# A change to a kernel

A Trainium2 kernel in Tile for eight cores. Each change is traced through the code before it is run; then its result is given, and at the end why.

## The inputs

From the reference program:

~~~python
D_MODEL = 1024
BATCH = 1
SEQ = 256
DEPTH = 2
ATTN_HEADS = 8
ATTN_HEAD_DIM = 64
ATTN_WIDTH = ATTN_HEADS * ATTN_HEAD_DIM
POOL_WINDOWS = (2, 4, 8, 16)
POOL_GROUPS = len(POOL_WINDOWS)
POOL_GROUP_DIM = 64
POOL_WIDTH = POOL_GROUPS * POOL_GROUP_DIM
SSM_GROUPS = 16
SSM_GROUP_DIM = 16
SSM_STATE = 64
SSM_WIDTH = SSM_GROUPS * SSM_GROUP_DIM
MIX_WIDTH = ATTN_WIDTH + POOL_WIDTH + SSM_WIDTH
Q_BLOCK = 128
Q_OFF = 0
K_OFF = Q_OFF + ATTN_WIDTH
V_OFF = K_OFF + ATTN_WIDTH
F_OFF = V_OFF + ATTN_WIDTH
P_OFF = F_OFF + ATTN_HEADS
S_OFF = P_OFF + POOL_WIDTH
N_IN = S_OFF + SSM_WIDTH
FFN_DIM = 2816
N_EXPERTS = 8
TOP_K = 2
EXPERT_DIM = 3584
N_DENSE = (DEPTH + 1) // 2
N_MOE = DEPTH // 2
RMS_EPS = 1e-6
DT_MIN = 1e-3
DT_MAX = 1e-1
NEG_INF = -1e30
kernel_name = "hybrid_fox_pool_s5_moe_trunk"
~~~

The reference program's inputs, by name, type and shape, before any split over the cores:

~~~text
x: bfloat16 [1, 256, 1024]
norm_mix_pre: bfloat16 [2, 1024]
norm_mix_post: bfloat16 [2, 1024]
norm_ffn_pre: bfloat16 [2, 1024]
norm_ffn_post: bfloat16 [2, 1024]
w_in: bfloat16 [2, 1024, 2056]
b_forget: bfloat16 [2, 8]
pool_w: bfloat16 [2, 4, 64, 64]
pool_scale: bfloat16 [2, 256]
ssm_a_re: bfloat16 [2, 16, 64]
ssm_a_im: bfloat16 [2, 16, 64]
ssm_b_re: bfloat16 [2, 16, 64, 16]
ssm_b_im: bfloat16 [2, 16, 64, 16]
ssm_c_re: bfloat16 [2, 16, 16, 64]
ssm_c_im: bfloat16 [2, 16, 16, 64]
ssm_d: bfloat16 [2, 16, 16]
ssm_log_dt: bfloat16 [2, 16]
ssm_w_glu: bfloat16 [2, 256, 256]
ssm_b_glu: bfloat16 [2, 256]
branch_norm_attn: bfloat16 [2, 512]
branch_norm_pool: bfloat16 [2, 256]
branch_norm_ssm: bfloat16 [2, 256]
w_out: bfloat16 [2, 1024, 1024]
ffn_w_gate: bfloat16 [1, 1024, 2816]
ffn_w_up: bfloat16 [1, 1024, 2816]
ffn_w_down: bfloat16 [1, 2816, 1024]
moe_router: bfloat16 [1, 1024, 8]
moe_w_gate: bfloat16 [1, 8, 1024, 3584]
moe_w_up: bfloat16 [1, 8, 1024, 3584]
moe_w_down: bfloat16 [1, 8, 3584, 1024]
~~~

## The kernel

This version passes the check below. Parts that the changes do not touch are left out, as marked.

~~~python
from contextlib import ExitStack
import ml_dtypes
import numpy as np
import concourse.bass as bass
from concourse import mybir
from concourse.kernels.custom_comms.mesh import tile_mesh_allgather_device, tile_mesh_alltoall_device
BF = mybir.dt.bfloat16
F16 = mybir.dt.float16
F32 = mybir.dt.float32
ACT = mybir.ActivationFunctionType
ALU = mybir.AluOpType
AX = mybir.AxisListType
GROUPS = [list(range(8))]
EIGHT = ("core_a", "core_b", "hbm")
EPS = 1e-6
MAGIC = 12582912.0
ET = mybir.EngineType
LNEXP = "natural_log_exp_and_others"
SYNC = mybir.DependencyInfo(mybir.DependencyClass.Sync, mybir.DependencyReason.DATA)
def input_shard_spec():
    return {
        "x": (None, EIGHT, None),
        "b_forget": (None, EIGHT),
        "pool_scale": (None, EIGHT),
        "ssm_a_re": (None, EIGHT, None),
        "ssm_a_im": (None, EIGHT, None),
        "ssm_b_re": (None, EIGHT, None, None),
        "ssm_b_im": (None, EIGHT, None, None),
        "ssm_c_re": (None, EIGHT, None, None),
        "ssm_c_im": (None, EIGHT, None, None),
        "ssm_d": (None, EIGHT, None),
        "ssm_log_dt": (None, EIGHT),
        "ffn_w_gate": (None, None, EIGHT),
        "ffn_w_up": (None, None, EIGHT),
        "ffn_w_down": (None, EIGHT, None),
        "moe_w_gate": (None, EIGHT, None, None),
        "moe_w_up": (None, EIGHT, None, None),
        "moe_w_down": (None, EIGHT, None, None),
    }
def _const_bf16():
    p = np.arange(128)
    ident = np.eye(128)
    tri = (p[:, None] <= p[None, :]).astype(np.float64)
    mask = np.where(p[None, :] <= p[:, None], 0.0, -1e30)
    branch = np.where(p < 64, 0, np.where(p < 96, 1, 2))
    width = np.where(p < 64, 512.0, 256.0)
    bones = (branch[:, None] == branch[None, :]) / width[None, :]
    ones = np.ones((128, 128))
    return np.concatenate([ident, tri, ones, mask, bones, ones / 1024.0], axis=1).astype(ml_dtypes.bfloat16)
def _pool_tables():
    t = np.arange(256)
    out = []
    for w in (2, 4, 8, 16):
        cnt = np.minimum(t + 1.0, w)
        a = ((t[None, :] <= t[:, None]) & (t[None, :] > t[:, None] - w)) / cnt[:, None] - np.eye(256)
        at = a.T
        out.append(np.concatenate([at[:128, :], at[128:, 128:]], axis=1))
    return np.concatenate(out, axis=0).astype(np.float16)
def _core_tables():
    out = np.zeros((8, 128, 16), np.float32)
    for e in range(8):
        out[e, :, e] = 1.0
        out[e, :, 8:8 + e] = 1.0
    return out.reshape(8 * 128, 16)
def kernel(tc, ins, outs):
    nc = tc.nc
# ... lines 67 to 70 left out
    ci_d = nc.inline_tensor(
        np.concatenate([np.eye(128), np.broadcast_to(np.arange(264), (128, 264))], axis=1).astype(np.float32), name="cf32"
    )
    pid = nc.partition_id()
    with (
        tc.sbuf_pool(name="wts", bufs=1) as wp,
        tc.sbuf_pool(name="const", bufs=1) as cp,
        tc.sbuf_pool(name="act", bufs=1) as ap,
        tc.psum_pool(name="psum", bufs=1) as pp,
        tc.manual_schedule(engines={ET.PE, ET.Activation, ET.DVE, ET.SP, ET.Pool}),
    ):
        def psA():
            return pp.tile([128, 512], F32, tag="pa", bufs=4, name="pa")
        def psD():
            return pp.tile([128, 512], F32, tag="pd", bufs=4, name="pd")
        def zero_banks(tag):
            banks = [pp.tile([128, 512], F32, tag=tag, bufs=4, name="zb") for _ in range(4)]
            for t in banks:
                nc.vector.memset(t[:], 0.0)
            return banks
        class Carve:
            def __init__(self):
                self.t, self.off = ap.tile([128, 2944], F32, tag="S", name="scr"), 0
            def __call__(self, n, dtype):
                w = n if dtype == F32 else (n + 1) // 2
                w = (w + 7) // 8 * 8
                a = self.t[:, self.off:self.off + w]
                self.off += w
                assert self.off <= 2944, self.off
                return a if dtype == F32 else a.bitcast(dtype)
        in_flight = []
        def bulk(dst, src):
            d = nc.sync.dma_start(out=dst, in_=src)
            if len(in_flight) >= 4:
                tc.add_manual_dep(d.ins, in_flight[-4].ins.name, SYNC, reason="few bulk loads in flight")
            in_flight.append(d)
        def load_win(l, start):
            w = wp.tile([128, 8, 512], BF, tag="win", name="win")
            src = ins["w_in"][l].rearrange("(k p) n -> p k n", p=128)
            start(w[:, :, 264:296], src[:, :, bass.ds(pid * 32 + 1800, 32)])
            start(w[:, :, 256:257], src[:, :, bass.ds(pid + 1536, 1)])
            for dst, off in ((128, pid * 64 + 1024), (192, (pid // 2) * 64 + 1544), (0, pid * 64), (64, pid * 64 + 512)):
                start(w[:, :, dst:dst + 64], src[:, :, bass.ds(off, 64)])
            return w
        def load_wout(l):
            w = wp.tile([128, 8, 1024], BF, tag="wout", name="wout")
            src = ins["w_out"][l]
            for lo, hi, p0, p1 in ((0, 512, 0, 64), (512, 768, 64, 96), (768, 1024, 96, 128)):
                rows = src[lo:hi, :].rearrange("(r p) n -> p r n", p=p1 - p0)
                for h in range(4):
                    bulk(w[p0:p1, 2 * h:2 * h + 2, :], rows[:, 2 * h:2 * h + 2, :])
            return w
        def load_gu(c):
            pair = []
            for key in ("moe_w_gate", "moe_w_up"):
                w = wp.tile([128, 8, 512], BF, tag=f"{key}{c}", name=f"w{c}")
                src = ins[key][0, 0].rearrange("(k p) n -> p k n", p=128)
                for h in range(4):
                    bulk(w[:, 2 * h:2 * h + 2, :], src[:, 2 * h:2 * h + 2, 512 * c:512 * (c + 1)])
                pair.append(w)
            wgu.append(pair)
        wd_src = ins["moe_w_down"][0, 0].rearrange("(k p) n -> p k n", p=128)
        def load_wd(k0, n, tag):
            w = wp.tile([128, n, 1024], BF, tag=tag, name="wd")
            for k in range(n):
                bulk(w[:, k, :], wd_src[:, k0 + k, :])
            return [w[:, k] for k in range(n)]
        C0 = Carve()
        hall0 = ap.tile([128, 8, 256], F16, tag="h4", bufs=2, name="hall")
        first = ExitStack()
        cc0 = first.enter_context(tc.collective(replica_groups=GROUPS, shared_outs=[hall0[:]], sems=1))
        xraw = C0(1024, BF)[0:32, :]
        nc.sync.dma_start(out=xraw, in_=ins["x"][0])
        cb = cp.tile([128, 768], BF, name="cb")
        nc.scalar.dma_start(out=cb[:], in_=cb_d[:, :])
        prow = cp.tile([128, 128], BF, name="prow")
        nc.vector.memset(prow[:], 0.0)
        nc.scalar.dma_start(out=prow[0:16, :], in_=ins["norm_mix_pre"].rearrange("l (k p) -> (l k) p", p=128))
        sp = cp.tile([128, 2, 4], BF, name="sp")
        for n, key in enumerate(("ssm_a_re", "ssm_a_im")):
            nc.gpsimd.dma_start(out=sp[:, :, n:n + 1], in_=ins[key].rearrange("l g (p o) -> (g p) l o", o=1))
        for g in range(2):
            nc.gpsimd.dma_start(out=sp[64 * g:64 * g + 64, :, 2:3], in_=ins["ssm_log_dt"][:, g:g + 1].partition_broadcast(64))
        nc.gpsimd.dma_start(out=sp[:, :, 3:4], in_=ins["b_forget"][:, :].partition_broadcast(128))
        win = load_win(0, lambda d, s: nc.sync.dma_start(out=d, in_=s))
        ci = cp.tile([128, 392], F32, name="ci")
        nc.scalar.dma_start(out=ci[:], in_=ci_d[:, :])
        identb, tri256, maskb = cb[:, 0:128], cb[:, 128:384], cb[:, 384:512]
        bones, ones1k = cb[:, 512:640], cb[:, 640:768]
        onesb = cb[:, 256:384]
        identf, iota, iota1 = ci[:, 0:128], ci[:, 128:384], ci[:, 129:385]
        idh = cp.tile([128, 128], F16, name="idh")
        identh = idh[:]
        tab = wp.tile([128, 4096], F32, tag="tab", name="tab")
        wglu = tab[:, 0:2048].bitcast(BF).rearrange("p (l r n) -> p l r n", l=2, r=8)
        tab_at = [2048]
        def intab(n, dtype):
            w = n if dtype == F32 else n // 2
            a = tab[:, tab_at[0]:tab_at[0] + w]
            tab_at[0] += (w + 7) // 8 * 8
            assert tab_at[0] <= 4096
            return a if dtype == F32 else a.bitcast(dtype)
        braw = intab(128, BF).rearrange("p (l n h) -> p l n h", l=2, n=2)
        craw = intab(512, BF)[0:32].rearrange("p (l n h) -> p l n h", l=2, n=2)
        nc.vector.memset(braw, 0.0)
        nc.vector.memset(craw, 0.0)
        for n, sfx in enumerate(("re", "im")):
            for g in range(2):
# ... lines 179 to 182 left out
                nc.sync.dma_start(
                    out=craw[16 * g:16 * g + 16, :, n, 64 * g:64 * g + 64],
                    in_=ins["ssm_c_" + sfx][:, g].rearrange("l h p -> h l p"),
                )
        core = cp.tile([128, 16], F32, name="core")
        nc.sync.dma_start(out=core[:], in_=ce_d[bass.ds(pid * 128, 128), :])
        sd = cp.tile([128, 4], BF, name="sd")
        nc.sync.dma_start(out=sd[0:32, 0:2].unsqueeze(2), in_=ins["ssm_d"].rearrange("l g (h o) -> (g h) l o", o=1))
        nc.sync.dma_start(out=sd[64:96, 2:4].unsqueeze(2), in_=ins["pool_scale"].rearrange("l (p o) -> p l o", o=1))
        apool = intab(384, F16)
        nc.sync.dma_start(out=apool, in_=cp_d[bass.ds((pid // 2) * 128, 128), :])
        pw = cp.tile([64, 2, 32], BF, name="pw")
        for l in range(2):
            nc.sync.dma_start(
                out=pw[:, l, :],
                in_=ins["pool_w"][l].rearrange("g c d -> (g c) d")[bass.ds((pid // 2) * 64, 64), bass.ds((pid % 2) * 32, 32)],
            )
        for n, key in ((1, "norm_mix_post"), (2, "norm_ffn_pre"), (3, "norm_ffn_post")):
            nc.sync.dma_start(out=prow[n * 16:(n + 1) * 16, :], in_=ins[key].rearrange("l (k p) -> (l k) p", p=128))
        for l in range(2):
            nc.sync.dma_start(out=wglu[96:128, l], in_=ins["ssm_w_glu"][l].rearrange("(r p) n -> p r n", p=32))
        for key, off, w in (("branch_norm_attn", 0, 64), ("branch_norm_pool", 64, 32), ("branch_norm_ssm", 96, 32)):
            nc.sync.dma_start(out=prow[64:80, off:off + w], in_=ins[key].rearrange("l (r p) -> (l r) p", p=w))
        bglu = intab(512, BF)[96:97].rearrange("p (l n) -> p l n", l=2)
        nc.sync.dma_start(out=bglu, in_=ins["ssm_b_glu"][:, :].unsqueeze(0))
        router = cp.tile([128, 8, 9], BF, name="router")
        nc.sync.dma_start(out=router[:, :, 0:8], in_=ins["moe_router"][0].rearrange("(k p) e -> p k e", p=128))
        nc.sync.dma_start(
            out=router[:, :, 8:9], in_=ins["moe_router"][0].rearrange("(k p) e -> p k e", p=128)[:, :, bass.ds(pid, 1)]
        )
        wout = load_wout(0)
        ffn = wp.tile([128, 8704], BF, tag="ffnw", name="ffn")
        ffg = ffn[:, 0:2816].rearrange("p (k n) -> p k n", k=8)
        ffu = ffn[:, 2816:5632].rearrange("p (k n) -> p k n", k=8)
        ffd = ffn[:, 5632:8704].rearrange("p (k n) -> p k n", k=3)
        for dst, key in ((ffg, "ffn_w_gate"), (ffu, "ffn_w_up")):
            src = ins[key][0].rearrange("(k p) n -> p k n", p=128)
            for h in range(4):
                bulk(dst[:, 2 * h:2 * h + 2, :], src[:, 2 * h:2 * h + 2, :])
        for k in range(2):
            bulk(ffd[:, k, :], ins["ffn_w_down"][0, 128 * k:128 * k + 128])
        bulk(ffd[0:96, 2, :], ins["ffn_w_down"][0, 256:352])
        wgu = []
        for c in range(2):
            load_gu(c)
        xT = ap.tile([128, 8, 32], F32, name="xT")
        for k in range(8):
            if k % 4 == 0:
                pt = pp.tile([128, 4, 32], BF, tag="pa", bufs=4, name="ptx")
            nc.tensor.transpose(pt[:, k % 4, :], xraw[:, 128 * k:128 * (k + 1)], identb[0:32, 0:32])
            if k % 4 == 3:
                nc.vector.tensor_copy(out=xT[:, k - 3:k + 1, :], in_=pt[:])
        epst = cp.tile([128, 1], F32, name="epst")
        nc.vector.memset(epst[:], EPS)
        par = cp.tile([128, 128], F32, name="par")
        def load_par(lo, hi):
            ptp = pp.tile([128, 128], BF, tag="pa", bufs=4, name="ptp")
            nc.tensor.transpose(ptp[:, 0:hi - lo], prow[lo:hi, :], identb[lo:hi, lo:hi])
            nc.vector.tensor_copy(out=par[:, lo:hi], in_=ptp[:, 0:hi - lo])
        def gvec(n, l):
            return par[:, n * 16 + l * 8:n * 16 + l * 8 + 8]
        nc.scalar.preload_act_table_set(LNEXP)
        load_par(0, 16)
        def over_t(v):
            return v.unsqueeze(2).to_broadcast([v.shape[0], 8, 32])
        def over_k(v):
            return v.unsqueeze(1).to_broadcast([v.shape[0], 8, 32])
        def rstd_of(src3, lhsT):
            sq = ap.tile([128, 8, 32], BF, tag="sq", bufs=2, name="sq")
            nc.scalar.activation(out=sq[:], in_=src3, func=ACT.Square)
            ss = psA()
            for k in range(8):
                nc.tensor.matmul(ss[:, 0:32], lhsT, sq[:, k, :], start=(k == 0), stop=(k == 7))
            r = ap.tile([128, 32], F32, tag="rstd", bufs=2, name="rstd")
            nc.scalar.activation(out=r[:], in_=ss[:, 0:32], func=ACT.Ln, bias=epst[:, 0:1])
            nc.scalar.activation(out=r[:], in_=r[:], func=ACT.Exp, scale=-0.5)
            return r
        def scaled(src3, g, r, dtype, name):
            t = ap.tile([128, 8, 32], F32, tag="xg", bufs=1, name="xg")
            nc.vector.tensor_tensor(out=t[:], in0=src3, in1=over_t(g), op=ALU.mult)
            o = ap.tile([128, 8, 32], dtype, tag=name, bufs=1, name=name)
            nc.vector.tensor_tensor(out=o[:], in0=t[:], in1=over_k(r[:]), op=ALU.mult)
            return o
        def prenorm_gather(n, l):
            r = rstd_of(xT[:], ones1k)
            h = scaled(xT[:], gvec(n, l), r, F16, "hown")
            hall = ap.tile([128, 8, 256], F16, tag="h4", bufs=2, name="hall")
            tile_mesh_allgather_device(
                tc, hall[:].rearrange("p k (r t) -> p k r t", r=8), h[:], "R p k t -> S p k R t", replica_groups=GROUPS
            )
            return hall[:]
        def postnorm_add(f3, n, l, dst=None):
            r = rstd_of(f3, ones1k)
            t = scaled(f3, gvec(n, l), r, F32, "mf")
            nc.vector.tensor_tensor(out=xT[:] if dst is None else dst, in0=xT[:], in1=t[:], op=ALU.add)
# ... lines 278 to 283 left out
        hT = hall0[:]
        TT = nc.vector.tensor_tensor
        spf = cp.tile([128, 2, 4], F32, name="spf")
        nc.vector.tensor_copy(out=spf[:], in_=sp[:])
        cs = intab(1024, F16).rearrange("p (l n t) -> p l n t", l=2, n=2)
        sv = cp.tile([128, 2, 16], F32, name="sv")
        def col(i, n=1):
            return sv[:, :, i:i + n]
        def ts(out, in0, a, b, op0, op1, eng=nc.vector):
            eng.tensor_scalar(out=out, in0=in0, scalar1=a, scalar2=b, op0=op0, op1=op1)
        are, aim = spf[:, :, 0:1], spf[:, :, 1:2]
        nc.scalar.activation(out=col(0), in_=spf[:, :, 2:3], func=ACT.Exp)
        TT(out=col(1), in0=are, in1=col(0), op=ALU.mult)
        TT(out=col(2), in0=aim, in1=col(0), op=ALU.mult)
# ... lines 298 to 300 left out
        TT(out=col(2), in0=col(2), in1=col(4), op=ALU.subtract)
        ts(col(11), col(2), 0.25, 0.0, ALU.add, ALU.add)
        ts(col(12), col(11), MAGIC, MAGIC, ALU.add, ALU.subtract)
        TT(out=col(11), in0=col(11), in1=col(12), op=ALU.subtract)
# ... lines 305 to 307 left out
        def turns(l, eng):
            for n, shift in ((0, 0.25), (1, 0.0)):
                ts(ph[l][:, n, :], iota, sv[:, l, 2:3], shift, ALU.mult, ALU.add, eng)
            ts(rn[l], ph[l], MAGIC, MAGIC, ALU.add, ALU.subtract, eng)
            eng.tensor_tensor(out=ph[l], in0=ph[l], in1=rn[l], op=ALU.subtract)
# ... lines 313 to 335 left out
        def scaled_c(l):
            ptc = pp.tile([128, 2, 32], BF, tag="pd", bufs=4, name="ptc")
            for n in range(2):
                nc.tensor.transpose(ptc[:, n, :], craw[:, l, n, :], identb[0:32, 0:32])
            cr, cim = sv[:, l, 8:9], sv[:, l, 9:10]
            tmp = ctmp[:, l]
            for n in range(2):
                ts(tmp[:, n, :], ptc[:, 1 - n, :], cim, 0.0, ALU.mult, ALU.add)
            nc.vector.scalar_tensor_tensor(out=cT[:, l, 0, :], in0=ptc[:, 0, :], scalar=cr, in1=tmp[:, 0, :], op0=ALU.mult, op1=ALU.subtract)
            nc.vector.scalar_tensor_tensor(out=cT[:, l, 1, :], in0=ptc[:, 1, :], scalar=cr, in1=tmp[:, 1, :], op0=ALU.mult, op1=ALU.add)
            ts(cT[:, l, 2, :], cT[:, l, 1, :], -1.0, 0.0, ALU.mult, ALU.add)
            ts(cT[:, l, 1, :], cT[:, l, 0, :], -1.0, 0.0, ALU.mult, ALU.add)
# ... lines 348 to 350 left out
        dd = cp.tile([32, 2, 32], BF, name="dd")
        sdf = cp.tile([128, 4], F32, name="sdf")
        for l in range(2):
            ptb = pp.tile([32, 2, 128], BF, tag="pa", bufs=4, name="ptb")
# ... lines 355 to 358 left out
        def params_rest():
            nc.vector.tensor_copy(out=sdf[0:32, 0:2], in_=sd[0:32, 0:2])
            nc.vector.tensor_copy(out=sdf[64:96, 2:4], in_=sd[64:96, 2:4])
            for l in range(2):
                ts(dd[:, l, :], identb[0:32, 0:32], sdf[0:32, l:l + 1], 0.0, ALU.mult, ALU.add)
        def mixer(l, hT, win, wout):
            def tok(k, b):
                return hT[:, k, 128 * b:128 * (b + 1)]
            C = Carve()
            mine = ap.tile([128, 256], F16, tag="mine", name="mine")
# ... lines 369 to 386 left out
            z = ap.tile([128, 2], F32, tag="z", name="z")
            za = ap.tile([128, 2], F32, tag="za", name="za")
# ... lines 389 to 399 left out
            zs = ap.tile([128, 2, 2], F32, tag="zs", name="zs")
            zh = ap.tile([128, 2], F16, tag="zh", name="zh")
# ... lines 402 to 430 left out
            def two(n):
                return cs[:, l, n, :].unsqueeze(1).to_broadcast([128, 2, 256])
            pr = C(384, F16)
            st = ap.tile([128, 6], F32, tag="st", name="st")
            dg = C(256, F16).rearrange("p (b n) -> p b n", b=2)
            spans = ((0, 128), (128, 256))
            def rowmax(b):
                lo, n = spans[b]
                nc.vector.tensor_reduce(out=st[:, b:b + 1], in_=p_s[b][:, 0:n], axis=AX.X, op=ALU.max, negate=True)
            def soft(b):
                lo, n = spans[b]
                nc.scalar.activation(
                    out=pr[:, lo:lo + n], in_=p_s[b][:, 0:n], func=ACT.Exp, bias=st[:, b:b + 1], accum_out=st[:, 2 + b:3 + b]
                )
            def diag(b):
                nc.vector.reciprocal(out=st[:, 4 + b:5 + b], in_=st[:, 2 + b:3 + b])
                ts(dg[:, b, :], identb, st[:, 4 + b:5 + b], 0.0, ALU.mult, ALU.add)
# ... lines 448 to 493 left out
            mix = ap.tile([128, 8, 32], F16, tag="mix", name="mix")
# ... lines 495 to 508 left out
            mf = ap.tile([128, 8, 32], F32, tag="mf", name="mf")
            nc.vector.tensor_copy(out=mf[0:96], in_=mix[0:96])
            gz = ap.tile([128, 8, 32], F32, tag="gz", name="gz")[96:128]
# ... lines 512 to 523 left out
        def exchange_sum(part):
            rec = ap.tile([128, 8, 256], F16, tag="h4", bufs=2, name="rec")
# ... lines 526 to 545 left out
        hT = prenorm_gather(2, 0)
        nc.scalar.preload_act_table_set("silu_and_others")
        hid = Carve()(768, F16).rearrange("p (m t) -> p m t", m=3)
        for m, w in enumerate((128, 128, 96)):
            p_a, p_b = psA(), psA()
            for k in range(8):
                nc.tensor.matmul(p_a[0:w, 0:256], ffg[:, k, 128 * m:128 * m + w], hT[:, k, :], start=(k == 0), stop=(k == 7))
            for k in range(8):
                nc.tensor.matmul(p_b[0:w, 0:256], ffu[:, k, 128 * m:128 * m + w], hT[:, k, :], start=(k == 0), stop=(k == 7))
            sg = ap.tile([128, 256], F32, tag="sg", bufs=2, name="sg")
            nc.scalar.activation(out=sg[0:w], in_=p_a[0:w, 0:256], func=ACT.Silu)
            nc.vector.tensor_tensor(out=hid[0:w, m, :], in0=sg[0:w], in1=p_b[0:w, 0:256], op=ALU.mult)
        nc.scalar.preload_act_table_set(LNEXP)
        part = ap.tile([128, 8, 8, 32], F16, tag="h4", bufs=2, name="part")
        for m in range(8):
            p_c = psD()
            for k, w in enumerate((128, 128, 96)):
                nc.tensor.matmul(p_c[:, 0:256], ffd[0:w, k, 128 * m:128 * (m + 1)], hid[0:w, k, :], start=(k == 0), stop=(k == 2))
            src = p_c[:, 0:256].rearrange("p (s t) -> p s t", s=8)
            if m % 2 == 0:
                nc.scalar.activation(out=part[:, :, m, :], in_=src, func=ACT.Copy)
            else:
                nc.vector.tensor_copy(out=part[:, :, m, :], in_=src)
        wd = load_wd(0, 8, "ffnw")
        postnorm_add(exchange_sum(part), 3, 0)
        hT = prenorm_gather(0, 1)
        mixer(1, hT, win1, wout1)
        wd += load_wd(8, 8, "wout")
        wd += load_wd(16, 8, "tab")
        wd += load_wd(24, 4, "win")
        hT = prenorm_gather(2, 1)
        gu = zero_banks("pa")
        htok = ap.tile([128, 2, 1024], F16, tag="h4", bufs=2, name="htok")
        p_l = psD()
        for b in range(2):
            for k in range(8):
                nc.tensor.matmul(p_l[:, 9 * b:9 * b + 9], hT[:, k, 128 * b:128 * (b + 1)], router[:, k, :], start=(k == 0), stop=(k == 7))
        lg = ap.tile([128, 2, 9], F32, tag="lg", name="lg")
        nc.vector.tensor_copy(out=lg[:], in_=p_l[:, 0:18].rearrange("p (b e) -> p b e", b=2))
        for b in range(2):
            for h in range(2):
                p_h = pp.tile([128, 4, 128], F16, tag="pd", bufs=4, name="p_h")
                for k in range(4):
                    nc.tensor.transpose(p_h[:, k, :], hT[:, 4 * h + k, 128 * b:128 * (b + 1)], identh)
                nc.scalar.activation(
                    out=htok[:, b, 512 * h:512 * (h + 1)].rearrange("p (k n) -> p k n", k=4), in_=p_h[:], func=ACT.Copy
                )
        top = ap.tile([128, 2, 8], F32, tag="top", name="top")
        tmp = ap.tile([128, 2, 8], F32, tag="tmp", name="tmp")
        ge = ap.tile([128, 2, 8], F32, tag="ge", name="ge")
        rt = ap.tile([128, 2, 6], F32, tag="rt", name="rt")
        def s(i):
            return rt[:, :, i:i + 1]
        l8 = lg[:, :, 0:8]
        le = lg[:, :, 8:9]
        le8 = le.to_broadcast([128, 2, 8])
        TT(out=tmp[:], in0=l8, in1=le8, op=ALU.is_equal)
        TT(out=ge[:], in0=l8, in1=le8, op=ALU.is_gt)
        TT(out=tmp[:], in0=tmp[:], in1=core[:, 8:16].unsqueeze(1).to_broadcast([128, 2, 8]), op=ALU.mult)
        nc.vector.max(out=top[:, 0, :], in_=lg[:, 0, 0:8])
        TT(out=tmp[:], in0=tmp[:], in1=ge[:], op=ALU.add)
        nc.vector.max(out=top[:, 1, :], in_=lg[:, 1, 0:8])
        nc.vector.tensor_reduce(out=rt[:, :, 1], in_=tmp[:], axis=AX.X, op=ALU.add)
        TT(out=s(2), in0=le, in1=top[:, :, 0:1], op=ALU.subtract)
        selh = ap.tile([128, 2], F16, tag="selh", name="selh")
        ts(selh[:], rt[:, :, 1], 1.5, 0.0, ALU.is_lt, ALU.add)
        TT(out=s(3), in0=top[:, :, 1:2], in1=top[:, :, 0:1], op=ALU.subtract)
        p_p = psD()
        for b in range(2):
            nc.tensor.matmul(p_p[:, 2:3], onesb, selh[:, b:b + 1], start=(b == 0), stop=(b == 1))
        for b in range(2):
            nc.tensor.matmul(p_p[:, b:b + 1], tri256[:, 0:128], selh[:, b:b + 1], start=True, stop=(b == 0))
            if b == 1:
                nc.tensor.matmul(p_p[:, 1:2], onesb, selh[:, 0:1], start=False, stop=True)
        nc.scalar.activation(out=rt[:, :, 2:4], in_=rt[:, :, 2:4], func=ACT.Exp)
        off = ap.tile([128, 2], F32, tag="off", name="off")
        ts(off[:], selh[:], -1000.0, 1000.0, ALU.mult, ALU.add)
        pos = ap.tile([128, 2], F32, tag="pos", name="pos")
        cnt = ap.tile([128, 1], mybir.dt.int32, tag="cnt", name="cnt")
        TT(out=pos[:], in0=p_p[:, 0:2], in1=off[:], op=ALU.add)
        sel = ap.tile([128, 2, 256], F16, tag="sel", name="sel")
        ts(cnt[:], p_p[:, 2:3], 1.0, 0.0, ALU.max, ALU.add)
        for b in range(2):
            ts(sel[:, b, :], iota1, pos[:, b:b + 1], 0.0, ALU.is_equal, ALU.add)
        n_sel = nc.values_load(cnt[0:1, 0:1], engines=[ET.PE], min_val=1, max_val=256)
        nreg = nc.tensor.shape_register(0)
        nc.tensor.move_shape([nreg], [[(1, n_sel)]])
        nc.scalar.preload_act_table_set("silu_and_others")
        def mm_n(o, lhsT, rhs, start, stop):
            nc.tensor.matmul(o.shape_from_register(nreg), lhsT, rhs.shape_from_register(nreg), start=start, stop=stop)
        S = Carve()
        hs = S(2048, BF).rearrange("p (k c) -> p k c", k=8)
        hid0 = S(1024, BF).rearrange("p (m c) -> p m c", m=4)
        y = S(2048, F16).rearrange("p (m c) -> p m c", m=8)
        sgT = S(512, F16).rearrange("p (j t) -> p j t", j=2)
        for q in range(4):
            p_h = psD()
            for k in range(2):
                for b in range(2):
                    nc.tensor.matmul(
                        p_h[:, 256 * k:256 * (k + 1)],
                        htok[:, b, 128 * (2 * q + k):128 * (2 * q + k + 1)],
                        sel[:, b, :],
                        start=(b == 0),
                        stop=(b == 1),
                    )
            (nc.vector.tensor_copy if q % 2 else nc.scalar.copy)(
                out=hs[:, 2 * q:2 * q + 2, :], in_=p_h[:].rearrange("p (k c) -> p k c", k=2)
            )
        def gate_up(m, hid):
            cw, mo = wgu[m // 4], 128 * (m % 4)
            p_a = gu[m % 4]
            for g in range(2):
                for k in range(8):
                    mm_n(p_a[:, 256 * g:256 * (g + 1)], cw[g][:, k, mo:mo + 128], hs[:, k, :], k == 0, k == 7)
            sg = ap.tile([128, 256], F32, tag="sg", bufs=2, name="sg")
            nc.scalar.activation(out=sg[:], in_=p_a[:, 0:256], func=ACT.Silu)
            TT(out=hid, in0=sg[:], in1=p_a[:, 256:512], op=ALU.mult)
        hid = []
        for m in range(4):
            hid.append(hid0[:, m, :])
            gate_up(m, hid[m])
        ts(s(3), s(3), 1.0, 0.0, ALU.add, ALU.add)
        nc.vector.reciprocal(out=s(3), in_=s(3))
        TT(out=s(2), in0=s(2), in1=s(3), op=ALU.mult)
        selg = ap.tile([128, 2, 256], F16, tag="selg", name="selg")
        for b in range(2):
            ts(selg[:, b, :], sel[:, b, :], rt[:, b, 2:3], 0.0, ALU.mult, ALU.add)
        p_g = pp.tile([128, 2, 256], F16, tag="pd", bufs=4, name="p_g")
        hid1 = wp.tile([128, 16, 256], BF, tag="moe_w_gate0", name="hid1")
        hid2 = wp.tile([128, 8, 256], BF, tag="moe_w_up0", name="hid2")
        for m in range(4, 28):
            hid.append(hid1[:, m - 4, :] if m < 20 else hid2[:, m - 20, :])
            gate_up(m, hid[m])
            if m == 5:
                for j in range(2):
                    for b in range(2):
                        nc.tensor.transpose(p_g[:, j, 128 * b:128 * (b + 1)], selg[:, b, 128 * j:128 * (j + 1)], identh)
                nc.vector.tensor_copy(out=sgT, in_=p_g[:])
                dn = zero_banks("pd")
        yT = wp.tile([128, 2, 1024], F16, tag="moe_w_gate1", name="yT")
        part = ap.tile([128, 8, 8, 32], F16, tag="h4", bufs=2, name="part")
        def turn(m0):
            pt = pp.tile([128, 2, 256], F16, tag="pa", bufs=4, name="pt")
            for j in range(2):
                for m in range(2):
                    nc.tensor.transpose(pt[:, j, 128 * m:128 * (m + 1)], y[:, m0 + m, 128 * j:128 * (j + 1)], identh)
            nc.vector.tensor_copy(out=yT[:, :, 128 * m0:128 * m0 + 256], in_=pt[:])
        def scatter(m0):
            p_c = psA()
            for m in range(2):
                for j in range(2):
                    nc.tensor.matmul(
                        p_c[:, 256 * m:256 * (m + 1)], yT[:, j, 128 * (m0 + m):128 * (m0 + m + 1)], sgT[:, j, :], start=(j == 0), stop=(j == 1)
                    )
            nc.scalar.activation(
                out=part[:, :, m0:m0 + 2, :].rearrange("p s m t -> p m s t"),
                in_=p_c[:].rearrange("p (m s t) -> p m s t", m=2, s=8),
                func=ACT.Copy,
            )
        for m in range(8):
            o = dn[m // 2][:, 256 * (m % 2):256 * (m % 2) + 256]
            for k in range(28):
                mm_n(o, wd[k][:, 128 * m:128 * (m + 1)], hid[k], k == 0, k == 27)
            (nc.vector.tensor_copy if m % 2 else nc.scalar.copy)(out=y[:, m, :], in_=o)
            if m % 2 == 0 and m > 0:
                turn(m - 2)
            elif m > 1:
                scatter(m - 3)
        turn(6)
        scatter(6)
        nc.scalar.preload_act_table_set(LNEXP)
        xo = ap.tile([128, 8, 32], BF, tag="xo", name="xo")
        postnorm_add(exchange_sum(part), 3, 1, xo[:])
        ob = Carve()(1024, BF)[0:32, :]
        for h in range(2):
            p_o = pp.tile([128, 512], BF, tag="pa", bufs=4, name="p_o")
            for k in range(4):
                nc.tensor.transpose(p_o[0:32, 128 * k:128 * (k + 1)], xo[:, 4 * h + k, :], identb)
            (nc.scalar.copy if h else nc.vector.tensor_copy)(out=ob[:, 512 * h:512 * (h + 1)], in_=p_o[0:32, :])
        oall = wp.tile([32, 8, 1024], BF, tag="wout", name="oall")
        tile_mesh_allgather_device(tc, oall[:], ob, "R p f -> S p R f", replica_groups=GROUPS)
        nc.sync.dma_start(out=out[0].rearrange("(r p) f -> p r f", p=32), in_=oall[:])
~~~

## The check

Each version is built for the chip and then run in the instruction-level simulator with its race detector on. The run must end, and the outputs must be finite and agree with the reference within bounds. A version can fail by a data race, a semaphore race, a deadlock, NaN or inf, wrong values, a read of memory that it has not written, or a refusal by the build. The simulator fills memory that was never written with NaN and refuses most reads of bytes that still belong to an earlier tile. Tile gives a tile its slot at its first write; tiles of one tag take their slots in the order in which the code first writes them, while other ready work may be reordered; a deadlock over slots is found when the kernel is built.

## Change 1, to the kernel above

~~~diff
--- before.py
+++ after.py
@@ -12,6 +12,7 @@
 AX = mybir.AxisListType
 GROUPS = [list(range(8))]
 EIGHT = ("core_a", "core_b", "hbm")
+PAIRS = ("core_a", "core_b")
 EPS = 1e-6
 MAGIC = 12582912.0
 ET = mybir.EngineType
@@ -33,9 +34,9 @@
         "ffn_w_gate": (None, None, EIGHT),
         "ffn_w_up": (None, None, EIGHT),
         "ffn_w_down": (None, EIGHT, None),
-        "moe_w_gate": (None, EIGHT, None, None),
-        "moe_w_up": (None, EIGHT, None, None),
-        "moe_w_down": (None, EIGHT, None, None),
+        "moe_w_gate": (None, PAIRS, None, "hbm"),
+        "moe_w_up": (None, PAIRS, None, "hbm"),
+        "moe_w_down": (None, PAIRS, "hbm", None),
     }
 def _const_bf16():
     p = np.arange(128)
@@ -58,9 +59,10 @@
     return np.concatenate(out, axis=0).astype(np.float16)
 def _core_tables():
     out = np.zeros((8, 128, 16), np.float32)
-    for e in range(8):
-        out[e, :, e] = 1.0
-        out[e, :, 8:8 + e] = 1.0
+    for r in range(8):
+        e = r // 2 * 2
+        out[r, :, 0:e] = 1.0
+        out[r, :, 8:8 + e + 1] = 1.0
     return out.reshape(8 * 128, 16)
 def kernel(tc, ins, outs):
     nc = tc.nc
@@ -124,12 +126,17 @@
             pair = []
             for key in ("moe_w_gate", "moe_w_up"):
                 w = wp.tile([128, 8, 512], BF, tag=f"{key}{c}", name=f"w{c}")
-                src = ins[key][0, 0].rearrange("(k p) n -> p k n", p=128)
-                for h in range(4):
-                    bulk(w[:, 2 * h:2 * h + 2, :], src[:, 2 * h:2 * h + 2, 512 * c:512 * (c + 1)])
+                for e in range(2):
+                    lo, hi = max(512 * c, 1792 * e), min(512 * (c + 1), 1792 * (e + 1))
+                    if lo >= hi:
+                        continue
+                    src = ins[key][0, e].rearrange("(k p) n -> p k n", p=128)[:, :, lo - 1792 * e:hi - 1792 * e]
+                    step = 2 if hi - lo == 512 else 4
+                    for k in range(0, 8, step):
+                        bulk(w[:, k:k + step, lo - 512 * c:hi - 512 * c], src[:, k:k + step, :])
                 pair.append(w)
             wgu.append(pair)
-        wd_src = ins["moe_w_down"][0, 0].rearrange("(k p) n -> p k n", p=128)
+        wd_src = ins["moe_w_down"][0].rearrange("e (k p) n -> p (e k) n", p=128)
         def load_wd(k0, n, tag):
             w = wp.tile([128, n, 1024], BF, tag=tag, name="wd")
             for k in range(n):
@@ -205,10 +212,10 @@
             nc.sync.dma_start(out=prow[64:80, off:off + w], in_=ins[key].rearrange("l (r p) -> (l r) p", p=w))
         bglu = intab(512, BF)[96:97].rearrange("p (l n) -> p l n", l=2)
         nc.sync.dma_start(out=bglu, in_=ins["ssm_b_glu"][:, :].unsqueeze(0))
-        router = cp.tile([128, 8, 9], BF, name="router")
+        router = cp.tile([128, 8, 10], BF, name="router")
         nc.sync.dma_start(out=router[:, :, 0:8], in_=ins["moe_router"][0].rearrange("(k p) e -> p k e", p=128))
         nc.sync.dma_start(
-            out=router[:, :, 8:9], in_=ins["moe_router"][0].rearrange("(k p) e -> p k e", p=128)[:, :, bass.ds(pid, 1)]
+            out=router[:, :, 8:10], in_=ins["moe_router"][0].rearrange("(k p) e -> p k e", p=128)[:, :, bass.ds(pid // 2 * 2, 2)]
         )
         wout = load_wout(0)
         ffn = wp.tile([128, 8704], BF, tag="ffnw", name="ffn")
@@ -575,13 +582,13 @@
         wd += load_wd(24, 4, "win")
         hT = prenorm_gather(2, 1)
         gu = zero_banks("pa")
-        htok = ap.tile([128, 2, 1024], F16, tag="h4", bufs=2, name="htok")
+        htok = ap.tile([128, 2, 1024], BF, tag="h4", bufs=2, name="htok")
         p_l = psD()
         for b in range(2):
             for k in range(8):
-                nc.tensor.matmul(p_l[:, 9 * b:9 * b + 9], hT[:, k, 128 * b:128 * (b + 1)], router[:, k, :], start=(k == 0), stop=(k == 7))
-        lg = ap.tile([128, 2, 9], F32, tag="lg", name="lg")
-        nc.vector.tensor_copy(out=lg[:], in_=p_l[:, 0:18].rearrange("p (b e) -> p b e", b=2))
+                nc.tensor.matmul(p_l[:, 10 * b:10 * b + 10], hT[:, k, 128 * b:128 * (b + 1)], router[:, k, :], start=(k == 0), stop=(k == 7))
+        lg = ap.tile([128, 2, 10], F32, tag="lg", name="lg")
+        nc.vector.tensor_copy(out=lg[:], in_=p_l[:, 0:20].rearrange("p (b e) -> p b e", b=2))
         for b in range(2):
             for h in range(2):
                 p_h = pp.tile([128, 4, 128], F16, tag="pd", bufs=4, name="p_h")
@@ -591,128 +598,151 @@
                     out=htok[:, b, 512 * h:512 * (h + 1)].rearrange("p (k n) -> p k n", k=4), in_=p_h[:], func=ACT.Copy
                 )
         top = ap.tile([128, 2, 8], F32, tag="top", name="top")
-        tmp = ap.tile([128, 2, 8], F32, tag="tmp", name="tmp")
-        ge = ap.tile([128, 2, 8], F32, tag="ge", name="ge")
-        rt = ap.tile([128, 2, 6], F32, tag="rt", name="rt")
-        def s(i):
-            return rt[:, :, i:i + 1]
-        l8 = lg[:, :, 0:8]
-        le = lg[:, :, 8:9]
-        le8 = le.to_broadcast([128, 2, 8])
+        tmp = ap.tile([128, 2, 2, 8], F32, tag="tmp", name="tmp")
+        ge = ap.tile([128, 2, 2, 8], F32, tag="ge", name="ge")
+        rank = ap.tile([128, 4], F32, tag="rank", name="rank")
+        gate = ap.tile([128, 2, 3], F32, tag="gate", name="gate")
+        gateh = ap.tile([128, 2, 2], F16, tag="gateh", name="gateh")
+        l8 = lg[:, :, 0:8].unsqueeze(2).to_broadcast([128, 2, 2, 8])
+        le8 = lg[:, :, 8:10].unsqueeze(3).to_broadcast([128, 2, 2, 8])
+        lower = core[:, 0:16].rearrange("p (e j) -> p e j", e=2).unsqueeze(1).to_broadcast([128, 2, 2, 8])
         TT(out=tmp[:], in0=l8, in1=le8, op=ALU.is_equal)
         TT(out=ge[:], in0=l8, in1=le8, op=ALU.is_gt)
-        TT(out=tmp[:], in0=tmp[:], in1=core[:, 8:16].unsqueeze(1).to_broadcast([128, 2, 8]), op=ALU.mult)
+        TT(out=tmp[:], in0=tmp[:], in1=lower, op=ALU.mult)
         nc.vector.max(out=top[:, 0, :], in_=lg[:, 0, 0:8])
         TT(out=tmp[:], in0=tmp[:], in1=ge[:], op=ALU.add)
         nc.vector.max(out=top[:, 1, :], in_=lg[:, 1, 0:8])
-        nc.vector.tensor_reduce(out=rt[:, :, 1], in_=tmp[:], axis=AX.X, op=ALU.add)
-        TT(out=s(2), in0=le, in1=top[:, :, 0:1], op=ALU.subtract)
-        selh = ap.tile([128, 2], F16, tag="selh", name="selh")
-        ts(selh[:], rt[:, :, 1], 1.5, 0.0, ALU.is_lt, ALU.add)
-        TT(out=s(3), in0=top[:, :, 1:2], in1=top[:, :, 0:1], op=ALU.subtract)
+        nc.vector.tensor_reduce(out=rank[:], in_=tmp[:].rearrange("p b e j -> p (b e) j"), axis=AX.X, op=ALU.add)
+        TT(out=gate[:, :, 0:2], in0=lg[:, :, 8:10], in1=top[:, :, 0:1].to_broadcast([128, 2, 2]), op=ALU.subtract)
+        selh = ap.tile([128, 4], F16, tag="selh", name="selh")
+        ts(selh[:], rank[:], 1.5, 0.0, ALU.is_lt, ALU.add)
+        TT(out=gate[:, :, 2:3], in0=top[:, :, 1:2], in1=top[:, :, 0:1], op=ALU.subtract)
         p_p = psD()
         for b in range(2):
-            nc.tensor.matmul(p_p[:, 2:3], onesb, selh[:, b:b + 1], start=(b == 0), stop=(b == 1))
-        for b in range(2):
-            nc.tensor.matmul(p_p[:, b:b + 1], tri256[:, 0:128], selh[:, b:b + 1], start=True, stop=(b == 0))
-            if b == 1:
-                nc.tensor.matmul(p_p[:, 1:2], onesb, selh[:, 0:1], start=False, stop=True)
-        nc.scalar.activation(out=rt[:, :, 2:4], in_=rt[:, :, 2:4], func=ACT.Exp)
-        off = ap.tile([128, 2], F32, tag="off", name="off")
+            nc.tensor.matmul(p_p[:, 4:6], onesb, selh[:, 2 * b:2 * b + 2], start=(b == 0), stop=(b == 1))
+        nc.tensor.matmul(p_p[:, 0:4], tri256[:, 0:128], selh[:], start=True, stop=False)
+        nc.tensor.matmul(p_p[:, 2:4], onesb, selh[:, 0:2], start=False, stop=True)
+        nc.scalar.activation(out=gate[:], in_=gate[:], func=ACT.Exp)
+        off = ap.tile([128, 4], F32, tag="off", name="off")
         ts(off[:], selh[:], -1000.0, 1000.0, ALU.mult, ALU.add)
-        pos = ap.tile([128, 2], F32, tag="pos", name="pos")
-        cnt = ap.tile([128, 1], mybir.dt.int32, tag="cnt", name="cnt")
-        TT(out=pos[:], in0=p_p[:, 0:2], in1=off[:], op=ALU.add)
-        sel = ap.tile([128, 2, 256], F16, tag="sel", name="sel")
-        ts(cnt[:], p_p[:, 2:3], 1.0, 0.0, ALU.max, ALU.add)
-        for b in range(2):
-            ts(sel[:, b, :], iota1, pos[:, b:b + 1], 0.0, ALU.is_equal, ALU.add)
-        n_sel = nc.values_load(cnt[0:1, 0:1], engines=[ET.PE], min_val=1, max_val=256)
-        nreg = nc.tensor.shape_register(0)
-        nc.tensor.move_shape([nreg], [[(1, n_sel)]])
+        pos = ap.tile([128, 4], F32, tag="pos", name="pos")
+        cnt = ap.tile([128, 2], mybir.dt.int32, tag="cnt", name="cnt")
+        TT(out=pos[:], in0=p_p[:, 0:4], in1=off[:], op=ALU.add)
+        ts(cnt[:], p_p[:, 4:6], 1.0, 0.0, ALU.max, ALU.add)
+        sel = ap.tile([128, 2, 2, 256], BF, tag="sel", name="sel")
+        def select(e):
+            for b in range(2):
+                ts(sel[:, e, b, :], iota1, pos[:, 2 * b + e:2 * b + e + 1], 0.0, ALU.is_equal, ALU.add)
+        select(0)
+        regs = []
+        for e in range(2):
+            n_sel = nc.values_load(cnt[0:1, e:e + 1], engines=[ET.PE], min_val=1, max_val=256)
+            regs.append(nc.tensor.shape_register(e))
+            nc.tensor.move_shape([regs[e]], [[(1, n_sel)]])
         nc.scalar.preload_act_table_set("silu_and_others")
-        def mm_n(o, lhsT, rhs, start, stop):
-            nc.tensor.matmul(o.shape_from_register(nreg), lhsT, rhs.shape_from_register(nreg), start=start, stop=stop)
+        def mm_n(e, o, lhsT, rhs, start, stop):
+            nc.tensor.matmul(o.shape_from_register(regs[e]), lhsT, rhs.shape_from_register(regs[e]), start=start, stop=stop)
         S = Carve()
-        hs = S(2048, BF).rearrange("p (k c) -> p k c", k=8)
+        hs = [S(2048, BF).rearrange("p (k c) -> p k c", k=8) for _ in range(2)]
+        y = [t.bitcast(F16) for t in hs]
         hid0 = S(1024, BF).rearrange("p (m c) -> p m c", m=4)
-        y = S(2048, F16).rearrange("p (m c) -> p m c", m=8)
-        sgT = S(512, F16).rearrange("p (j t) -> p j t", j=2)
-        for q in range(4):
-            p_h = psD()
-            for k in range(2):
-                for b in range(2):
-                    nc.tensor.matmul(
-                        p_h[:, 256 * k:256 * (k + 1)],
-                        htok[:, b, 128 * (2 * q + k):128 * (2 * q + k + 1)],
-                        sel[:, b, :],
-                        start=(b == 0),
-                        stop=(b == 1),
-                    )
-            (nc.vector.tensor_copy if q % 2 else nc.scalar.copy)(
-                out=hs[:, 2 * q:2 * q + 2, :], in_=p_h[:].rearrange("p (k c) -> p k c", k=2)
-            )
-        def gate_up(m, hid):
+        def gather(e, banks):
+            for q in range(4):
+                for k in range(2):
+                    for b in range(2):
+                        mm_n(
+                            e,
+                            banks[q][:, 256 * k:256 * (k + 1)],
+                            htok[:, b, 128 * (2 * q + k):128 * (2 * q + k + 1)],
+                            sel[:, e, b, :],
+                            b == 0,
+                            b == 1,
+                        )
+                (nc.vector.tensor_copy if q % 2 else nc.scalar.copy)(
+                    out=hs[e][:, 2 * q:2 * q + 2, :], in_=banks[q][:].rearrange("p (k c) -> p k c", k=2)
+                )
+        hid = []
+        def gate_up(m):
+            e = m // 14
             cw, mo = wgu[m // 4], 128 * (m % 4)
             p_a = gu[m % 4]
             for g in range(2):
                 for k in range(8):
-                    mm_n(p_a[:, 256 * g:256 * (g + 1)], cw[g][:, k, mo:mo + 128], hs[:, k, :], k == 0, k == 7)
+                    mm_n(e, p_a[:, 256 * g:256 * (g + 1)], cw[g][:, k, mo:mo + 128], hs[e][:, k, :], k == 0, k == 7)
             sg = ap.tile([128, 256], F32, tag="sg", bufs=2, name="sg")
             nc.scalar.activation(out=sg[:], in_=p_a[:, 0:256], func=ACT.Silu)
-            TT(out=hid, in0=sg[:], in1=p_a[:, 256:512], op=ALU.mult)
-        hid = []
+            TT(out=hid[m], in0=sg[:], in1=p_a[:, 256:512], op=ALU.mult)
+        gather(0, gu)
         for m in range(4):
             hid.append(hid0[:, m, :])
-            gate_up(m, hid[m])
-        ts(s(3), s(3), 1.0, 0.0, ALU.add, ALU.add)
-        nc.vector.reciprocal(out=s(3), in_=s(3))
-        TT(out=s(2), in0=s(2), in1=s(3), op=ALU.mult)
-        selg = ap.tile([128, 2, 256], F16, tag="selg", name="selg")
-        for b in range(2):
-            ts(selg[:, b, :], sel[:, b, :], rt[:, b, 2:3], 0.0, ALU.mult, ALU.add)
-        p_g = pp.tile([128, 2, 256], F16, tag="pd", bufs=4, name="p_g")
+            gate_up(m)
+        select(1)
+        dn = zero_banks("pd")
         hid1 = wp.tile([128, 16, 256], BF, tag="moe_w_gate0", name="hid1")
         hid2 = wp.tile([128, 8, 256], BF, tag="moe_w_up0", name="hid2")
+        selT = ap.tile([128, 2, 2, 256], BF, tag="selT", name="selT")
+        gcol = ap.tile([128, 4], F32, tag="gcol", name="gcol")
+        def combine(e, bank):
+            pt = bank[:, 0:256].bitcast(BF).rearrange("p (j t) -> p j t", j=2)
+            for j in range(2):
+                for b in range(2):
+                    nc.tensor.transpose(pt[:, j, 128 * b:128 * (b + 1)], sel[:, e, b, 128 * j:128 * (j + 1)], identb)
+            nc.vector.tensor_copy(out=selT[:, e], in_=pt)
+            for j in range(2):
+                for b in range(2):
+                    nc.tensor.matmul(
+                        bank[:, 256 + j:257 + j], sel[:, e, b, 128 * j:128 * (j + 1)], gateh[:, b, e:e + 1], start=(b == 0), stop=(b == 1)
+                    )
+            nc.vector.tensor_copy(out=gcol[:, 2 * e:2 * e + 2], in_=bank[:, 256:258])
         for m in range(4, 28):
             hid.append(hid1[:, m - 4, :] if m < 20 else hid2[:, m - 20, :])
-            gate_up(m, hid[m])
+            gate_up(m)
+            if m == 8:
+                gather(1, dn)
             if m == 5:
-                for j in range(2):
-                    for b in range(2):
-                        nc.tensor.transpose(p_g[:, j, 128 * b:128 * (b + 1)], selg[:, b, 128 * j:128 * (j + 1)], identh)
-                nc.vector.tensor_copy(out=sgT, in_=p_g[:])
-                dn = zero_banks("pd")
-        yT = wp.tile([128, 2, 1024], F16, tag="moe_w_gate1", name="yT")
+                ts(gate[:, :, 2:3], gate[:, :, 2:3], 1.0, 0.0, ALU.add, ALU.add)
+                nc.vector.reciprocal(out=gate[:, :, 2:3], in_=gate[:, :, 2:3])
+                TT(out=gateh[:], in0=gate[:, :, 0:2], in1=gate[:, :, 2:3].to_broadcast([128, 2, 2]), op=ALU.mult)
+            if m == 16:
+                combine(0, dn[0])
+                combine(1, dn[1])
+        yT = wp.tile([128, 2, 2, 1024], F16, tag="moe_w_gate1", name="yT")
         part = ap.tile([128, 8, 8, 32], F16, tag="h4", bufs=2, name="part")
-        def turn(m0):
+        def turn(e, m0):
             pt = pp.tile([128, 2, 256], F16, tag="pa", bufs=4, name="pt")
             for j in range(2):
                 for m in range(2):
-                    nc.tensor.transpose(pt[:, j, 128 * m:128 * (m + 1)], y[:, m0 + m, 128 * j:128 * (j + 1)], identh)
-            nc.vector.tensor_copy(out=yT[:, :, 128 * m0:128 * m0 + 256], in_=pt[:])
+                    nc.tensor.transpose(pt[:, j, 128 * m:128 * (m + 1)], y[e][:, m0 + m, 128 * j:128 * (j + 1)], identh)
+            for j in range(2):
+                ts(yT[:, e, j, 128 * m0:128 * m0 + 256], pt[:, j, :], gcol[:, 2 * e + j:2 * e + j + 1], 0.0, ALU.mult, ALU.add)
         def scatter(m0):
             p_c = psA()
             for m in range(2):
-                for j in range(2):
-                    nc.tensor.matmul(
-                        p_c[:, 256 * m:256 * (m + 1)], yT[:, j, 128 * (m0 + m):128 * (m0 + m + 1)], sgT[:, j, :], start=(j == 0), stop=(j == 1)
-                    )
+                for e in range(2):
+                    for j in range(2):
+                        nc.tensor.matmul(
+                            p_c[:, 256 * m:256 * (m + 1)],
+                            yT[:, e, j, 128 * (m0 + m):128 * (m0 + m + 1)],
+                            selT[:, e, j, :],
+                            start=(e == 0 and j == 0),
+                            stop=(e == 1 and j == 1),
+                        )
             nc.scalar.activation(
                 out=part[:, :, m0:m0 + 2, :].rearrange("p s m t -> p m s t"),
                 in_=p_c[:].rearrange("p (m s t) -> p m s t", m=2, s=8),
                 func=ACT.Copy,
             )
-        for m in range(8):
-            o = dn[m // 2][:, 256 * (m % 2):256 * (m % 2) + 256]
-            for k in range(28):
-                mm_n(o, wd[k][:, 128 * m:128 * (m + 1)], hid[k], k == 0, k == 27)
-            (nc.vector.tensor_copy if m % 2 else nc.scalar.copy)(out=y[:, m, :], in_=o)
-            if m % 2 == 0 and m > 0:
-                turn(m - 2)
-            elif m > 1:
-                scatter(m - 3)
-        turn(6)
+        for e in range(2):
+            for m in range(8):
+                o = dn[m // 2][:, 256 * (m % 2):256 * (m % 2) + 256]
+                for k in range(14):
+                    mm_n(e, o, wd[14 * e + k][:, 128 * m:128 * (m + 1)], hid[14 * e + k], k == 0, k == 13)
+                (nc.vector.tensor_copy if m % 2 else nc.scalar.copy)(out=y[e][:, m, :], in_=o)
+                if m % 2 == 0 and m > 0:
+                    turn(e, m - 2)
+                elif e == 1 and m > 1:
+                    scatter(m - 3)
+            turn(e, 6)
         scatter(6)
         nc.scalar.preload_act_table_set(LNEXP)
         xo = ap.tile([128, 8, 32], BF, tag="xo", name="xo")
~~~

### Trace

1. Hunks in order.
 - `PAIRS` and the spec: each core's gate/up weights become 2 experts x 1024 x 1792, and down becomes 2 x 1792 x 1024.
 - `_core_tables`: two 8-wide tie masks per core.
 - `load_gu`, `wd_src`: new source slices, same tags.
 - `router` and `lg`: 10 columns, and `p_l` 20.
 - `htok`, `sel`: bf16. The ranking tiles cover two experts; `p_p` uses columns 0:6.
 - Two shape registers; `gather` uses banks `gu`, then `dn`. `y` aliases `hs`. `combine` uses `dn[0]` and `dn[1]`.
 - `yT`, `turn`, `scatter` and the down loop run per expert.

2. Do shard and mask name the same experts? The first two axes give four pairs, two experts each; `hbm` halves 3584 to 1792. Rank r uses `r // 2 * 2`, and the router takes `bass.ds(pid // 2 * 2, 2)`. For r=5, e=4: columns 0:4 mark j<4 and 8:13 mark j<5, as required for experts 4 and 5. This agrees with the axis order of `EIGHT`.

3. Weight loads. c=0: lo=0, hi=512, step 2, four loads. c=3: expert 0 gives 1536..1792 into columns 0:256, expert 1 gives 0..256 into 256:512, step 4. c=6: expert 1, 3072..3584, source 1280..1792. All 512 columns are written each time. `gate_up` at m=14 reads `wgu[3]` at offset 256, the first column of expert 1. Down: 1792 = 14*128, so `(e k)` has one uniform stride, and `wd[14 * e + k]` matches. m=27 ends at hidden column 3584.

4. Ranking. `lg` columns 8:10 broadcast over j, `l8` over e, `lower` over b; each has shape 128x2x2x8, three free dims. The reduction yields column 2b+e. `tri256` on all four columns gives in-block prefixes, then `onesb` on `selh[:, 0:2]` adds block 0 counts to columns 2:4. Does the earlier group at 4:6 suffer from `start=True`? It is complete, and the Trainium skill's PSUM page says only bits are cleared, not data. Columns 0:2 never get a `stop=True` of their own; the same page says that flag has no observable effect on hardware. Columns 2:4 had their bits set by the `tri256` matmul, so the add accumulates.

5. Slots. `pos` and `iota1` (1..256) select column count-1; unselected tokens hold at least 1000. `cnt[:, e]` comes from column 4+e, so `regs[e]` is that expert's count, at least 1. `sel[:, e, b]` is fully written by `select(e)` before its gather.

6. Does `gather(0, gu)` read unwritten columns? `mm_n` writes n0 columns of each half, and the copy reads all 512. `zero_banks("pa")` has filled all four banks, so the tail is 0. Then `gate_up(0)` overwrites `gu[0]` after the ACT copy of that bank. At m=14 a bank may hold expert 0 values past n1; they reach `hid` columns past n1, which the down `mm_n` of expert 1 never reads. If n1 > n0, the extra columns are freshly written by `start`. No unwritten byte is read.

7. `gather(1, dn)` at m=8: `dn` was memset after `gate_up(3)`. The six earlier `pd` tiles (`p_l`, four `p_h`, `p_p`) have readers that all precede that point: lg copy, ACT copies, `pos` and `cnt`. So four slots come free and no cycle appears. `select(1)` precedes it, and `htok` keeps its slot until then; `part` replaces `hall`, whose readers are long past.

8. `combine` at m=16. The bf16 transposes fill f32 columns 0:256 of the bank, dtype equal to the input, in aligned pairs. `gateh` was written at m=5. Column 256 accumulates over b, then column 257; the second `start` clears bits of a finished column. `gcol` gets the gate of each slot, exactly 0 for a slot without a token. PE and DVE alternate on one bank; Tile orders such pairs.

9. Does the stale tail in `dn` poison anything? Down e=0, m=0 writes n0 columns of `dn[0]` half 0; past them lie pairs of bf16 0/1. As f32 these are 0, a subnormal, 1.0 or about 1.002, all finite. Other halves hold gathered activations, gate columns, or for e=1 older y values. `turn` multiplies those rows by `gcol` = 0, and `selT` is 0 there too. Finite times zero closes the NaN question.

10. Does `y` overwrite live `hs`? `hs[0]` is last read at m=13 and `hs[1]` at m=27. `y[e]` is first written in the down loop, after both, on the same tile `S`, so the dependency is tracked. The carve totals 1024+1024+512 = 2560 words, below 2944.

11. Tail loops. `turn(0, 0)` comes at m=2 and `turn(0, 6)` after m=7. For e=1, m=3 runs `scatter(0)` after `turn(1, 0)`; m=7 runs `scatter(4)`; the last is `scatter(6)`. Each reads `yT` for both experts, already written. The four-matmul group starts at e=0, j=0 and ends at e=1, j=1, half by half. `yT` is 8192 bytes, as is its slot `moe_w_gate1`, whose weights end with m=7. `pa` banks free up after m=24..27.

12. Space, in bytes per partition. Weights: 8192+16384+16384+17408+14*8192 = 173056. Constants: about 4896. Activations: `S` 11776, `h4` 8192, `sel` 2048, `selT` 2048, `sg` 2048, remaining printed tiles about 8288, total 34400. Sum 212352 against about 208 KiB: about 640 spare. The old version sums to about 210112. Unprinted lines may hold tiles, so this stays a possible build refusal, not a shown one.

13. Operands: GpSimd gains nothing in PSUM, all matmul outputs are f32, transposes keep their dtype, and scalars `gcol` and `pos` are f32. Mixed bf16 and fp16 matmul pairs do not involve fp32. `exchange_sum` is partly left out and unchanged; it sums eight partials, which the halved hidden width needs.

14. Weighing: no printed line shows a fault. The riskiest new access is the read of stale `dn` tails into `y`, closed by the zero `gcol` in `turn` over finite data. The remaining doubt is the thin SBUF margin. The forecast is a pass.

Verdict before the run: it passes the check (chance of passing: 77 in 100).

### Result

The version passed the check.

## Why change 1 passed

A near version read memory that it had not written, or went out of bounds:

~~~text
concourse.bass_interp.WorkerFailure: Worker process crashed during simulation: 1 (exit code 1), 2 (exit code 1), 3 (exit code 1), 4 (exit code 1), 5 (exit code 1), 6 (exit code 1), 7 (exit code 1), 8 (exit code 1)
Worker 1 raised RuntimeError: Attempt to read data for psum tensor zb_1393 (id: 79) accessed memory that's potentially conflicting with
- zb_136 (line 89, id: 5)
- p_h_1315 (line 593, id: 75)
~~~

From that version to this one:

~~~diff
--- before.py
+++ after.py
@@ -86,6 +86,9 @@
         def psD():
             return pp.tile([128, 512], F32, tag="pd", bufs=4, name="pd")
-        def four_banks(tag):
-            return [pp.tile([128, 512], F32, tag=tag, bufs=4, name="zb") for _ in range(4)]
+        def zero_banks(tag):
+            banks = [pp.tile([128, 512], F32, tag=tag, bufs=4, name="zb") for _ in range(4)]
+            for t in banks:
+                nc.vector.memset(t[:], 0.0)
+            return banks
         class Carve:
             def __init__(self):
@@ -157,6 +160,4 @@
             nc.gpsimd.dma_start(out=sp[64 * g:64 * g + 64, :, 2:3], in_=ins["ssm_log_dt"][:, g:g + 1].partition_broadcast(64))
         nc.gpsimd.dma_start(out=sp[:, :, 3:4], in_=ins["b_forget"][:, :].partition_broadcast(128))
-        for t in four_banks("pa") + four_banks("pd"):
-            nc.vector.memset(t[:], 0.0)
         win = load_win(0, lambda d, s: nc.sync.dma_start(out=d, in_=s))
         ci = cp.tile([128, 392], F32, name="ci")
@@ -581,5 +582,5 @@
         wd += load_wd(24, 4, "win")
         hT = prenorm_gather(2, 1)
-        gu = four_banks("pa")
+        gu = zero_banks("pa")
         htok = ap.tile([128, 2, 1024], BF, tag="h4", bufs=2, name="htok")
         p_l = psD()
@@ -672,10 +673,10 @@
             nc.scalar.activation(out=sg[:], in_=p_a[:, 0:256], func=ACT.Silu)
             TT(out=hid[m], in0=sg[:], in1=p_a[:, 256:512], op=ALU.mult)
-        dn = four_banks("pd")
-        gather(0, dn)
+        gather(0, gu)
         for m in range(4):
             hid.append(hid0[:, m, :])
             gate_up(m)
         select(1)
+        dn = zero_banks("pd")
         hid1 = wp.tile([128, 16, 256], BF, tag="moe_w_gate0", name="hid1")
         hid2 = wp.tile([128, 8, 256], BF, tag="moe_w_up0", name="hid2")
~~~

The place most easily broken is the first gather. `mm_n` writes only the register's count of columns in each 256-column half, yet the copy into `hs[e]` reads all 512 columns through `in_=banks[q][:]`. In this version the tail is written under the same tile: `zero_banks` runs `nc.vector.memset(t[:], 0.0)` on each bank it allocates, before `gather(0, gu)`, and `dn = zero_banks("pd")` does it before `gather(1, dn)`.

The near version had `four_banks`, which only allocates, and cleared eight banks once at the start as other tiles. Its message says the read of `zb_1393` met bytes still held by `zb_136` and `p_h_1315`. `p_h` has tag `pd`, so `zb_1393` is a `dn` bank and `zb_136` an early cleared one. The message does not name the reading instruction; it is likely the copy in `gather(0, dn)`. Whether the unzeroed `gu` banks, whose halves `gate_up` reads whole, would also be refused was not run.

The rule comes from the check's text and this message: bytes belong to the tile that wrote them, so zeros written under an earlier tile do not count. The earlier kernel gathered with full-width matmuls, so its copy had no unwritten tail.

On a chip. No chip run of this version is shown, and a pass in the simulator leaves that open.

The trace in hindsight. The forecast was right. Step 6 decided it: it asks whether `gather(0, gu)` reads unwritten columns and closes that with `zero_banks`; step 7 covers `dn`.

Step 9: "or about 1.002" cannot occur, since it needs two adjacent tokens in one slot and each row of `selT` holds at most one 1; the zero `gcol` still closes it. Its "Other halves" is also wrong for `dn[1]`: `combine(1, dn[1])` leaves bf16 0/1 pairs in that bank's first half too, which the same zero covers.

Step 12: "about 8288" recounts to 8256 with 32-byte padding, so activations are 34368, the total 212320, the spare about 500 (not "640"), and the old version 210080 (not "210112").

The pass settles the space doubt, which hung on left-out tiles. Step 13's eight partials rest on the partly left-out `exchange_sum`.

To carry over. When a matmul's width comes from a register but a later copy reads the whole bank, check that the rest of the bank is written under that same tile; a clear made under an earlier tile of the same tag does not count for the check.
